# A change to a kernel

A Trainium2 kernel in Tile. Each change is traced through the code before it is run; then its result is given, and at the end why.

## The inputs

From the reference program:

~~~python
D_MODEL = 1024
BATCH = 1
SEQ = 256
DEPTH = 1
D_FF = 2816
EPS = 1e-6
N_HEADS_MLA = 16
QK_NOPE = 64
QK_ROPE = 32
QK_HEAD = QK_NOPE + QK_ROPE
V_HEAD = 64
Q_LORA = 384
KV_LORA = 256
ROPE_BASE = 10000.0
Q_BLOCK = 128
D_INNER = 2 * D_MODEL
SSM_HEAD_DIM = 64
SSM_HEADS = D_INNER // SSM_HEAD_DIM
SSM_GROUPS = 4
D_STATE = 128
CONV_WIDTH = 5
CHUNK = 128
XBC_DIM = D_INNER + 2 * SSM_GROUPS * D_STATE
IN_SPLITS = (Q_LORA, KV_LORA, QK_ROPE, D_INNER, XBC_DIM, SSM_HEADS, SSM_HEADS, D_MODEL, D_MODEL)
IN_DIM = sum(IN_SPLITS)
kernel_name = "hybrid_mla_bissd_macaron_block"
~~~

The reference program's inputs, by name, type and shape:

~~~text
x: float32 [1, 256, 1024]
positions: int32 [1, 256]
ffn1_norm: float32 [1, 1024]
ffn1_w_gate: float32 [1, 1024, 2816]
ffn1_w_up: float32 [1, 1024, 2816]
ffn1_w_down: float32 [1, 2816, 1024]
mix_norm: float32 [1, 1024]
w_in: float32 [1, 1024, 7904]
q_a_norm: float32 [1, 384]
w_q_b: float32 [1, 384, 1536]
kv_a_norm: float32 [1, 256]
w_kv_b: float32 [1, 256, 2048]
q_head_norm: float32 [1, 96]
k_head_norm: float32 [1, 96]
conv_w: float32 [1, 5, 1, 3072]
conv_b: float32 [1, 3072]
a_log_fwd: float32 [1, 32]
a_log_bwd: float32 [1, 32]
dt_bias_fwd: float32 [1, 32]
dt_bias_bwd: float32 [1, 32]
d_skip: float32 [1, 32]
ssm_norm: float32 [1, 2048]
w_attn_branch: float32 [1, 1024, 1024]
w_ssm_branch: float32 [1, 2048, 1024]
w_out: float32 [1, 1024, 1024]
ffn2_norm: float32 [1, 1024]
ffn2_w_gate: float32 [1, 1024, 2816]
ffn2_w_up: float32 [1, 1024, 2816]
ffn2_w_down: float32 [1, 2816, 1024]
~~~

## The kernel

This version passes the check below.

~~~python
from contextlib import ExitStack
import numpy as np
import concourse.bass as bass
import concourse.tile as tile
from concourse import mybir
F32 = mybir.dt.float32
F32R = mybir.dt.float32r
I32 = mybir.dt.int32
AF = mybir.ActivationFunctionType
ALU = mybir.AluOpType
PSUM = bass.MemoryType.PSUM
P = 128
T = 256
DM = 1024
DFF = 2816
KD = DM // P
KF = DFF // P
EPS = 1e-6
RAWB, WB = 4, 4
NMM, NPL, NG = 3, 2, 3
EB, PRB, QKB = 4, 2, 2
PREF = (8, 10, 12, 14, 16, 18)
WPRI = 50
A0, DA = -0.0991, 0.1594
S0, DS, SF = 0.0193, 0.182, 0.896
F0, FS = 0.3821, 0.0646
NH = 16
HD = 96
NOPE = 64
ROPE = 32
HG = 2
NHG = NH // HG
G = 4
CW = 5
RHD = float(np.sqrt(HD))
PI = float(np.float32(np.pi))
V_F1, V_MIX, V_F2, V_QA, V_KVA, V_SSM, V_DSK, V_CW, V_CB = 0, 8, 16, 24, 27, 29, 45, 61, 181
V_N = 205
R_DTB, R_AL, R_GQ, R_GK, R_IF = 0, 64, 128, 224, 320
R_N = 336
C_ID, C_TF, C_TB, C_S1, C_S2 = 0, 128, 256, 384, 448
C_N = 480
def _parts(value, bits, n):
    out = []
    rest = value
    for _ in range(n - 1):
        e = np.floor(np.log2(abs(rest)))
        q = 2.0 ** (e - bits + 1)
        part = np.floor(rest / q) * q
        out.append(float(part))
        rest -= part
    out.append(float(np.float32(rest)))
    return out
def build(ctx, tc, A, out, dbg=None):
    nc = tc.nc
    V, S, TE = nc.vector, nc.scalar, nc.tensor
    dbg = dbg or {}
    def pool(name, bufs=1, **kw):
        return tc.tile_pool(name=name, bufs=bufs, **kw)
    cp = ctx.enter_context(pool("const"))
    rawp = ctx.enter_context(pool("raw", RAWB))
    wp = ctx.enter_context(pool("w", WB))
    xp = ctx.enter_context(pool("x"))
    xnp = ctx.enter_context(pool("xn", 2))
    sm = ctx.enter_context(pool("small", 2))
    def dump(name, ap):
        if name in dbg:
            nc.sync.dma_start(dbg[name], ap)
    def copy(dst, src, scale=1.0):
        S.activation(dst, src, AF.Copy, scale=scale)
    def tt(dst, a, b, op):
        V.tensor_tensor(out=dst, in0=a, in1=b, op=op)
    def stt(dst, a, s, b, op0, op1):
        V.scalar_tensor_tensor(out=dst, in0=a, scalar=s, in1=b, op0=op0, op1=op1)
    def ts(dst, a, s1, s2, op0, op1=None):
        if op1 is None:
            V.tensor_scalar(out=dst, in0=a, scalar1=s1, scalar2=None, op0=op0)
        else:
            V.tensor_scalar(out=dst, in0=a, scalar1=s1, scalar2=s2, op0=op0, op1=op1)
    class Piece:
        def __init__(self, hi, lo):
            self.hi, self.lo = hi, lo
    def wload(src, sizes, pri=WPRI, pl=None):
        o = 0
        res = []
        for s in sizes:
            raw = rawp.tile([P, 1088], F32, tag="raw", name="raw")
            nc.sync.dma_start(raw[:, :s], src[:, o:o + s])
            hi = (pl or wp).tile([P, 1024 if pl else 1088], F32R, tag="whi", name="whi")
            lo = (pl or wp).tile([P, 1024 if pl else 1088], F32R, tag="wlo", name="wlo")
            with tc.high_priority(pri):
                copy(hi[:, :s], raw[:, :s])
                tt(lo[:, :s], raw[:, :s], hi[:, :s], ALU.subtract)
            res.append(Piece(hi, lo))
            o += s
        return res
    def split(hi, lo, src, scale=None):
        if scale is None:
            copy(hi, src)
            tt(lo, src, hi, ALU.subtract)
        else:
            copy(hi, src, scale)
            stt(lo, src, scale, hi, ALU.mult, ALU.subtract)
    def mm3(ps, whi, wlo, xhi, xlo, first, last):
        TE.matmul(ps, whi, xhi, start=first, stop=False)
        TE.matmul(ps, whi, xlo, start=False, stop=False)
        TE.matmul(ps, wlo, xhi, start=False, stop=last)
    def wstat(ps, pieces, xh, xl, k0, first, last):
        ks = [(pc, j) for pc, j0, n in pieces for j in range(j0, j0 + n)]
        for i, (pc, j) in enumerate(ks):
            mm3(ps, pc.hi[:, j * P:(j + 1) * P], pc.lo[:, j * P:(j + 1) * P],
                xh[:, k0 + i], xl[:, k0 + i], first and i == 0, last and i == len(ks) - 1)
    def rsqrt(y, v, n):
        t = sm.tile([P, 8], I32, tag="rs_t", name="rs_t")[:, :n]
        a = sm.tile([P, 8], F32, tag="rs_a", name="rs_a")[:, :n]
        w = sm.tile([P, 8], F32, tag="rs_w", name="rs_w")[:, :n]
        ts(t, v.bitcast(I32), 1, None, ALU.logical_shift_right)
        ts(y.bitcast(I32), t, -1.0, float(0x5F3759DF), ALU.mult, ALU.add)
        ts(w, v, -0.5, None, ALU.mult)
        for _ in range(3):
            tt(a, y, y, ALU.mult)
            tt(a, a, w, ALU.mult)
            stt(y, a, 1.5, y, ALU.add, ALU.mult)
    vec = cp.tile([P, V_N], F32, name="vec")
    row = cp.tile([P, R_N], F32, name="row")
    cst = cp.tile([P, C_N], F32, name="cst")
    x = xp.tile([P, KD, T], F32, name="x")
    nc.scalar.dma_start(vec, A["vec"])
    nc.sync.dma_start(x[:, 0:2], A["xt"][:, 0:2])
    nc.scalar.dma_start(x[:, 2:4], A["xt"][:, 2:4])
    nc.scalar.dma_start(x[:, 4:8], A["xt"][:, 4:8])
    ident = cst[:, C_ID:C_ID + P]
    triF = cst[:, C_TF:C_TF + P]
    triB = cst[:, C_TB:C_TB + P]
    ones = cp.tile([P, P], F32, name="ones")
    V.memset(ones, 1.0)
    halfpi = cp.tile([P, 1], F32, name="halfpi")
    V.memset(halfpi, PI / 2)
    def token_sums(psp, sq, tag):
        ps = psp.tile([P, 512], F32, tag=tag, name="ps_sum")
        for t in range(2):
            TE.matmul(ps[:, t:t + 1], sq[:, t * P:(t + 1) * P], ones[:, 0:1], start=True, stop=True)
        return ps[:, 0:2]
    def token_rows(psp, r, tag):
        dg = sm.tile([P, 2, P], F32, tag="diag", name="diag", bufs=1)
        for t in range(2):
            ts(dg[:, t], ident, r[:, t:t + 1], None, ALU.mult)
        ps = psp.tile([P, 512], F32, tag=tag, name="ps_rows")
        TE.matmul(ps[:, :T], ones, dg.rearrange("p a b -> p (a b)"), start=True, stop=True)
        return ps[:, :T]
    def norm_rows(psp, sq, n, tag):
        v = sm.tile([P, 2], F32, tag="nv", name="nv")
        r = sm.tile([P, 2], F32, tag="nr", name="nr")
        ts(v, token_sums(psp, sq, tag), 1.0 / n, EPS, ALU.mult, ALU.add)
        rsqrt(r, v, 2)
        return token_rows(psp, r, tag)
    def xn_tiles():
        xh = xnp.tile([P, KD, T], F32R, tag="xh", name="xh")
        xl = xnp.tile([P, KD, T], F32R, tag="xl", name="xl")
        return xh, xl
    class Norm:
        def __init__(self, vcol):
            self.xh, self.xl = xn_tiles()
            self.vcol = vcol
            self.acc = sm.tile([P, T], F32, tag="nacc", name="nacc", bufs=1)
            self.n = 0
        def add(self, k):
            self.scale(k)
            self.square(k)
        def scale(self, k):
            g = vec[:, self.vcol + k:self.vcol + k + 1]
            split(self.xh[:, k], self.xl[:, k], x[:, k], g)
        def square(self, k):
            if self.n == 0:
                S.activation(self.acc, x[:, k], AF.Square)
            else:
                sq = sm.tile([P, T], F32, tag="nsq", name="nsq", bufs=1)
                S.activation(sq, x[:, k], AF.Square)
                tt(self.acc, self.acc, sq, ALU.add)
            self.n += 1
        def finish(self, psp, tag):
            R = sm.tile([P, T], F32, tag="R", name="R", bufs=1)
            copy(R, norm_rows(psp, self.acc, DM, tag))
            return R
    def ffn(norm, wgu, wd, after, hook=None):
        with ExitStack() as es:
            hp = es.enter_context(pool("h", reuse_waits="tile"))
            ev = es.enter_context(pool("ev", 3, reuse_waits="tile"))
            ps_mm = es.enter_context(pool("ps_f", 6, space=PSUM, reuse_waits="tile"))
            ps_r = es.enter_context(pool("ps_fr", 2, space=PSUM, reuse_waits="tile"))
            hh = hp.tile([P, KF, T], F32R, name="hh")
            hl = hp.tile([P, KF, T], F32R, name="hl")
            R = None
            for f in range(KF):
                ps = ps_mm.tile([P, 2, T], F32, tag="mm", name="ps_gu")
                if f == 0 and hook:
                    pcs = wload(wgu[f], [512], 0)
                    for k in range(KD):
                        norm.scale(k)
                    pcs += wload(wgu[f, :, 512:2048], [512] * 3, 0)
                    for j in range(2):
                        wstat(ps[:, j], [(pcs[2 * j], 0, 4), (pcs[2 * j + 1], 0, 4)], norm.xh, norm.xl, 0, True, True)
                else:
                    pcs = wload(wgu[f], [1024, 1024])
                    for j in range(2):
                        wstat(ps[:, j], [(pcs[j], 0, KD)], norm.xh, norm.xl, 0, True, True)
                if hook:
                    hook(f)
                if R is None:
                    R = norm.finish(ps_r, "r")
                gu = ev.tile([P, 2, T], F32, tag="gu", name="gu")
                tt(gu, ps, R.unsqueeze(1).to_broadcast([P, 2, T]), ALU.mult)
                sg = ev.tile([P, T], F32, tag="sg", name="sg")
                S.activation(sg, gu[:, 0], AF.Silu)
                tt(sg, sg, gu[:, 1], ALU.mult)
                split(hh[:, f], hl[:, f], sg)
            for d in range(KD):
                ps = ps_mm.tile([P, 2, T], F32, tag="mm", name="ps_d")
                for c in range(2):
                    pcs = wload(wd[d, c], [768, 640])
                    wstat(ps[:, 0], [(pcs[0], 0, 6), (pcs[1], 0, 5)], hh, hl, 11 * c, c == 0, c == 1)
                stt(x[:, d], ps[:, 0], 0.5, x[:, d], ALU.mult, ALU.add)
                after(d)
    CCq = cp.tile([P, 2, ROPE], F32, name="CCq")
    SSq = cp.tile([P, 2, ROPE], F32, name="SSq")
    CCk = cp.tile([P, 2, ROPE], F32, name="CCk")
    SSk = cp.tile([P, 2, ROPE], F32, name="SSk")
    gqk = cp.tile([P, NOPE], F32, name="gqk")
    sel1 = cp.tile([P, 64], F32R, name="sel1")
    sel2 = cp.tile([P, 32], F32R, name="sel2")
    eye = cp.tile([P, P], F32R, name="eye")
    msk4 = cp.tile([P, 4, P], F32R, name="msk4")
    msk = (msk4[:, 2:4], msk4[:, 0:2], msk4[:, 1:3])
    aneg = cp.tile([P, 64], F32, name="aneg")
    def tables():
        H = ROPE // 2
        pos = sm.tile([P, 2], I32, tag="pos", name="pos", bufs=1)
        nc.sync.dma_start(pos, A["pos"])
        nc.sync.dma_start(row, A["row"])
        V.tensor_copy(sel1, cst[:, C_S1:C_S1 + 64])
        V.tensor_copy(sel2, cst[:, C_S2:C_S2 + 32])
        V.tensor_copy(eye, ident)
        ts(msk4[:, 0], ones, 1.0, 2.0 ** 100, ALU.subtract, ALU.mult)
        ts(msk4[:, 1], triB, 1.0, 2.0 ** 100, ALU.subtract, ALU.mult)
        ts(msk4[:, 2], triF, 1.0, 2.0 ** 100, ALU.subtract, ALU.mult)
        ts(msk4[:, 3], ones, 1.0, 2.0 ** 100, ALU.subtract, ALU.mult)
        posf = sm.tile([P, 2], F32, tag="posf", name="posf", bufs=1)
        V.tensor_copy(posf, pos)
        def tmp(name):
            return sm.tile([P, 2, H], F32, tag=name, name=name, bufs=1)
        r, n1, n2, s = tmp("rp_r"), tmp("rp_n1"), tmp("rp_n2"), tmp("rp_s")
        for t in range(2):
            ts(r[:, t], row[:, R_IF:R_IF + H], posf[:, t:t + 1], None, ALU.mult)
        MAGIC = 12582912.0
        big = _parts(2 * np.pi * 2.0 ** 14, 9, 6)
        one = _parts(2 * np.pi, 9, 4)
        ts(n1, r, 1.0 / (2 * np.pi * 2.0 ** 14), MAGIC, ALU.mult, ALU.add)
        ts(n1, n1, MAGIC, None, ALU.subtract)
        for c in big[:3]:
            stt(r, n1, -c, r, ALU.mult, ALU.add)
        ts(n2, r, 1.0 / (2 * np.pi), MAGIC, ALU.mult, ALU.add)
        ts(n2, n2, MAGIC, None, ALU.subtract)
        for c in one[:2]:
            stt(r, n2, -c, r, ALU.mult, ALU.add)
        for c in big[3:]:
            stt(r, n1, -c, r, ALU.mult, ALU.add)
        for c in one[2:]:
            stt(r, n2, -c, r, ALU.mult, ALU.add)
        ts(r, r, -3.1415925, 3.1415925, ALU.max, ALU.min)
        sin, cos = tmp("rp_sin"), tmp("rp_cos")
        S.activation(sin, r, AF.Sin)
        stt(s, r, -1.0, r, ALU.mult, ALU.max)
        S.activation(cos, s, AF.Sin, bias=halfpi, scale=-1.0)
        for CC, SS, g0, f in ((CCq, SSq, R_GQ + NOPE, 1.0), (CCk, SSk, R_GK + NOPE, RHD)):
            g1 = row[:, g0:g0 + H].unsqueeze(1).to_broadcast([P, 2, H])
            g2 = row[:, g0 + H:g0 + 2 * H].unsqueeze(1).to_broadcast([P, 2, H])
            stt(CC[:, :, 0:H], cos, f, g1, ALU.mult, ALU.mult)
            stt(CC[:, :, H:], cos, f, g2, ALU.mult, ALU.mult)
            stt(SS[:, :, 0:H], sin, -f, g2, ALU.mult, ALU.mult)
            stt(SS[:, :, H:], sin, f, g1, ALU.mult, ALU.mult)
        stt(gqk, row[:, R_GQ:R_GQ + NOPE], RHD, row[:, R_GK:R_GK + NOPE], ALU.mult, ALU.mult)
        dump("CCq", CCq)
        dump("SSq", SSq)
    n1 = Norm(V_F1)
    nm = Norm(V_MIX)
    pre_es = ctx.enter_context(ExitStack())
    first, pre = [], []
    def hook(f):
        if f == 0:
            nc.sync.dma_start(cst, A["cst"])
            for k in range(KD):
                n1.square(k)
        elif f == 3:
            tables()
        elif f in PREF:
            c, j = divmod(PREF.index(f), 2)
            if not first:
                pre.append(pre_es.enter_context(pool("pre", len(PREF), side="right")))
            first.extend(wload(A["w_in0"][c, :, 1024 * j:1024 * j + 1024], [1024], 0, pre[0]))
    ffn(n1, A["w_gu1"], A["w_d1"], lambda d: nm.add(d), hook)
    dump("x1", x)
    with ExitStack() as es:
        mp = es.enter_context(pool("mix", reuse_waits="tile"))
        m0_es = es.enter_context(ExitStack())
        m0 = m0_es.enter_context(pool("m0", reuse_waits="tile"))
        ps_mm = es.enter_context(pool("ps_mm", NMM, space=PSUM, reuse_waits="tile"))
        ps_pl = es.enter_context(pool("ps_pl", NPL, space=PSUM, reuse_waits="tile"))
        ps_g = es.enter_context(pool("ps_g", NG, space=PSUM, reuse_waits="tile"))
        def gbank(name):
            return ps_g.tile([P, 512], F32, tag="g", name=name)
        cqh = mp.tile([P, 3, T], F32R, name="cqh")
        cql = mp.tile([P, 3, T], F32R, name="cql")
        ckh = mp.tile([P, 2, T], F32R, name="ckh")
        ckl = mp.tile([P, 2, T], F32R, name="ckl")
        smt = m0.tile([P, 2, P], F32, name="smt")
        R = None
        craw = []
        for c in range(3):
            pcs, first = first[:2], first[2:]
            ps = ps_mm.tile([P, 2, T], F32, tag="mm", name="ps_in0")
            for j in range(2):
                wstat(ps[:, j], [(pcs[j], 0, KD)], nm.xh, nm.xl, 0, True, True)
            if R is None:
                R = nm.finish(ps_g, "g")
            cr = m0.tile([P, 2, T], F32, tag="cr", name="cr", bufs=3)
            tt(cr, ps, R.unsqueeze(1).to_broadcast([P, 2, T]), ALU.mult)
            craw += [cr[:, 0], cr[:, 1]]
        pre_es.close()
        ss = es.enter_context(pool("ssd", reuse_waits="tile", side="right"))
        xh, xl = xn_tiles()
        for k in range(KD):
            xr = m0.tile([P, T], F32, tag="xr", name="xr", bufs=2)
            stt(xr, x[:, k], vec[:, V_MIX + k:V_MIX + k + 1], R, ALU.mult, ALU.mult)
            split(xh[:, k], xl[:, k], xr)
        def latent(src, hi, lo, vcol, n):
            acc = sm.tile([P, T], F32, tag="nacc", name="lacc", bufs=1)
            for i, s in enumerate(src):
                if i == 0:
                    S.activation(acc, s, AF.Square)
                else:
                    sq = sm.tile([P, T], F32, tag="nsq", name="lsq", bufs=1)
                    S.activation(sq, s, AF.Square)
                    tt(acc, acc, sq, ALU.add)
                split(hi[:, i], lo[:, i], s, vec[:, vcol + i:vcol + i + 1])
            v = mp.tile([P, 2], F32, name=f"v_{vcol}", tag=f"v_{vcol}")
            ts(v, token_sums(ps_g, acc, "g"), 1.0 / n, EPS, ALU.mult, ALU.add)
            return v
        vq = latent(craw[0:3], cqh, cql, V_QA, 384.0)
        vk = latent(craw[3:5], ckh, ckl, V_KVA, 256.0)
        rk = mp.tile([P, 2], F32, name="rk")
        rsqrt(rk, vk, 2)
        hc = mp.tile([P, 2, 2], F32, name="hc")
        ts(hc[:, 0], vq, EPS * HD, None, ALU.mult)
        pt = gbank("ps_smt")
        for t in range(2):
            TE.transpose(pt[:, t * P:(t + 1) * P], craw[5][:, t * P:(t + 1) * P], ident)
        copy(smt, pt[:, :T].rearrange("p (a b) -> p a b", a=2))
        kpe = smt[:, :, 64:96]
        H = ROPE // 2
        kr = mp.tile([P, 2, ROPE], F32, name="kr")
        krs = m0.tile([P, 2, ROPE], F32, name="krs")
        kss = mp.tile([P, 2], F32, name="kss")
        tt(krs, kpe, kpe, ALU.mult)
        V.tensor_reduce(out=kss, in_=krs, axis=mybir.AxisListType.X, op=ALU.add)
        tt(kr, kpe, CCk, ALU.mult)
        tt(krs[:, :, 0:H], kpe[:, :, H:], SSk[:, :, 0:H], ALU.mult)
        tt(krs[:, :, H:], kpe[:, :, 0:H], SSk[:, :, H:], ALU.mult)
        tt(kr, kr, krs, ALU.add)
        ts(hc[:, 1], kss, EPS * HD, None, ALU.add)
        u = m0.tile([P, 2, 64], F32, name="dt_u")
        e = m0.tile([P, 2, 64], F32, name="dt_e")
        dt = mp.tile([P, 2, 64], F32, name="dt")
        tt(u, smt[:, :, 0:64], row[:, R_DTB:R_DTB + 64].unsqueeze(1).to_broadcast([P, 2, 64]), ALU.add)
        stt(e, u, -1.0, u, ALU.mult, ALU.max)
        S.activation(e, e, AF.Exp, scale=-1.0)
        S.activation(aneg, row[:, R_AL:R_AL + 64], AF.Exp)
        q = m0.tile([P, 2, 64], F32, name="dt_q")
        ts(q, e, 2.0, None, ALU.add)
        V.reciprocal(out=q, in_=q)
        tt(e, e, q, ALU.mult)
        tt(q, e, e, ALU.mult)
        pl = m0.tile([P, 2, 64], F32, name="dt_p")
        ts(pl, q, 1.0 / 17.0, None, ALU.mult)
        for c in (15.0, 13.0, 11.0, 9.0, 7.0, 5.0, 3.0):
            stt(pl, pl, 1.0 / c, q, ALU.add, ALU.mult)
        stt(pl, pl, 1.0, e, ALU.add, ALU.mult)
        ts(u, u, 0.0, None, ALU.max)
        stt(dt, pl, 2.0, u, ALU.mult, ALU.add)
        da = m0.tile([P, 2, 64], F32, name="da")
        stt(da, dt, -1.0, aneg.unsqueeze(1).to_broadcast([P, 2, 64]), ALU.mult, ALU.mult)
        dump("dt", dt)
        sgt = m0.tile([P, 2, P], F32, name="sgt")
        ts(sgt[:, 0], triF, 1.0, None, ALU.subtract)
        ts(sgt[:, 1], triB, 1.0, None, ALU.subtract)
        pa = gbank("ps_acs")
        for o, c, m in ((0, 0, sgt[:, 0]), (0, 1, triF), (32, 0, triB), (32, 1, sgt[:, 1])):
            TE.matmul(pa[:, c * 64 + o:c * 64 + o + 32], m, da[:, c, o:o + 32], start=True, stop=True)
        acs = mp.tile([P, 2, 64], F32, name="acs")
        V.tensor_copy(acs, pa[:, :P].rearrange("p (a b) -> p a b", a=2))
        nacs = mp.tile([P, 2, 64], F32, name="nacs")
        ts(nacs, acs, -1.0, None, ALU.mult)
        st1 = mp.tile([P, T], F32R, name="st1")
        st2 = mp.tile([P, T], F32R, name="st2")
        dup = m0.tile([P, 2, 2, P], F32, name="dup")
        for c in range(2):
            V.tensor_copy(dup[:, 0, c].rearrange("p (a b) -> p a b", a=2),
                          acs[:, c].unsqueeze(1).to_broadcast([P, 2, 64]))
            o = 32 * (1 - c)
            V.tensor_copy(dup[:, 1, c].rearrange("p (a b) -> p a b", a=4),
                          acs[:, c, o:o + 32].unsqueeze(1).to_broadcast([P, 4, 32]))
        pd = gbank("ps_dup")
        for i in range(2):
            for c in range(2):
                TE.transpose(pd[:, (2 * i + c) * P:(2 * i + c + 1) * P], dup[:, i, c], ident)
        copy(st1, pd[:, 0:T])
        tt(st1[64:128], pd[64:128, 0:T], st1[64:128], ALU.subtract)
        copy(st2, pd[:, T:2 * T])
        tt(st2[32:64], pd[32:64, T:2 * T], st2[32:64], ALU.subtract)
        dump("acs", acs)
        ah, al = xn_tiles()
        mh = mp.tile([P, 8, T], F32R, name="mh")
        ml = mp.tile([P, 8, T], F32R, name="ml")
        mpb = mp.tile([P, 8, T], F32, name="mpb")
        m0_es.close()
        at_es = es.enter_context(ExitStack())
        at = at_es.enter_context(pool("attn", reuse_waits="tile"))
        def in_group(g):
            xz = []
            def pair(c):
                xc = ss.tile([P, 2, T], F32, tag="xz", name="xz", bufs=10)
                xz.append(xc)
                pcs = wload(A["w_in1"][g, c], [1024, 1024])
                ps = ps_mm.tile([P, 2, T], F32, tag="mm", name="ps_in1")
                for j in range(2):
                    wstat(ps[:, j], [(pcs[j], 0, KD)], xh, xl, 0, True, True)
                for j in range(2 if c < 3 else 0):
                    i = 2 * c + j
                    ci = V_CW + (6 * g + i) * CW
                    cb = V_CB + 6 * g + i
                    S.activation(xc[:, j], ps[:, j], AF.Identity, bias=vec[:, cb:cb + 1],
                                 scale=vec[:, ci + 2:ci + 3])
                    for w in (0, 1, 3, 4):
                        s = w - 2
                        a0, a1 = max(0, -s), min(T, T - s)
                        stt(xc[:, j, a0:a1], ps[:, j, a0 + s:a1 + s], vec[:, ci + w:ci + w + 1],
                            xc[:, j, a0:a1], ALU.mult, ALU.add)
                if c >= 3:
                    last = S.activation(xc, ps, AF.Copy)
                if c == 4:
                    with tc.issue_after(last.ins), tc.high_priority():
                        for xc in xz:
                            S.activation(xc, xc, AF.Silu)
            return xz, [lambda c=c: pair(c) for c in range(5)]
        ends = [None, None]
        def attn_group(g):
            st = {}
            def proj():
                qs = at.tile([P, 2, HG * HD], F32, tag="qs", name="qs", bufs=1)
                kv = at.tile([P, 2, HG * P], F32, tag="kv", name="kv", bufs=2)
                (pw,) = wload(A["w_qkv"][g], [3 * HG * HD + 2 * HG * P])
                ko = 3 * HG * HD
                for t in range(2):
                    tk = slice(t * P, (t + 1) * P)
                    ps = gbank("ps_qkv")
                    pq, pk = ps[:, :HG * HD], ps[:, 256:256 + HG * P]
                    for k in range(3):
                        w = slice(k * HG * HD, (k + 1) * HG * HD)
                        TE.matmul(pq, cqh[:, k, tk], pw.hi[:, w], start=k == 0, stop=False)
                        TE.matmul(pq, cqh[:, k, tk], pw.lo[:, w], start=False, stop=False)
                        TE.matmul(pq, cql[:, k, tk], pw.hi[:, w], start=False, stop=k == 2)
                    for k in range(2):
                        w = slice(ko + k * HG * P, ko + (k + 1) * HG * P)
                        TE.matmul(pk, ckh[:, k, tk], pw.hi[:, w], start=k == 0, stop=False)
                        TE.matmul(pk, ckh[:, k, tk], pw.lo[:, w], start=False, stop=False)
                        TE.matmul(pk, ckl[:, k, tk], pw.hi[:, w], start=False, stop=k == 1)
                    copy(qs[:, t], pq)
                    copy(kv[:, t], pk, rk[:, t:t + 1])
                sq = at.tile([P, 512], F32, tag="pr", name="sq", bufs=PRB)[:, :2 * HG * HD].rearrange("p (t h d) -> p t h d", t=2, h=HG)
                v = at.tile([P, 2, 2, HG], F32, tag="hv", name="hv", bufs=2)
                r = at.tile([P, 2, 2, HG], F32, tag="hr", name="hr", bufs=2)
                q4 = qs.rearrange("p t (h d) -> p t h d", h=HG)
                k4 = kv[:, :, 0:HG * NOPE].rearrange("p t (h d) -> p t h d", h=HG)
                S.activation(sq, q4, AF.Square)
                V.tensor_reduce(out=v[:, 0], in_=sq, axis=mybir.AxisListType.X, op=ALU.add)
                S.activation(sq[:, :, :, :NOPE], k4, AF.Square)
                V.tensor_reduce(out=v[:, 1], in_=sq[:, :, :, :NOPE], axis=mybir.AxisListType.X, op=ALU.add)
                tt(v, v, hc.unsqueeze(3).to_broadcast([P, 2, 2, HG]), ALU.add)
                rsqrt(r.rearrange("p a b c -> p (a b c)"), v.rearrange("p a b c -> p (a b c)"), 4 * HG)
                qr = q4[:, :, :, NOPE:]
                m2 = at.tile([P, 2, HG, ROPE], F32, tag="m2", name="m2", bufs=1)
                b = [P, 2, HG, H]
                tt(m2[:, :, :, 0:H], qr[:, :, :, H:], SSq[:, :, 0:H].unsqueeze(2).to_broadcast(b), ALU.mult)
                tt(m2[:, :, :, H:], qr[:, :, :, 0:H], SSq[:, :, H:].unsqueeze(2).to_broadcast(b), ALU.mult)
                tt(qr, qr, CCq.unsqueeze(2).to_broadcast([P, 2, HG, ROPE]), ALU.mult)
                tt(qr, qr, m2, ALU.add)
                ka = at.tile([P, 2, HG, HD], F32, tag="ka", name="ka", bufs=1)
                kn = ka[:, :, :, :NOPE].rearrange("p t h d -> p (t h) d")
                tt(ka[:, :, :, :NOPE], k4, r[:, 1].unsqueeze(3).to_broadcast([P, 2, HG, NOPE]), ALU.mult)
                tt(kn, kn, gqk.unsqueeze(1).to_broadcast([P, 2 * HG, NOPE]), ALU.mult)
                tt(ka[:, :, :, NOPE:], kr.unsqueeze(2).to_broadcast([P, 2, HG, ROPE]),
                   r[:, 1].unsqueeze(3).to_broadcast([P, 2, HG, ROPE]), ALU.mult)
                rs = r[:, 0]
                st.update(qs=qs, kv=kv, ka=ka, rs=rs)
            def head(h):
                qs, kv, ka, rs = st["qs"], st["kv"], st["ka"], st["rs"]
                pt = gbank("ps_qkT")
                for t in range(2):
                    TE.transpose(pt[:HD, t * P:(t + 1) * P], qs[:, t, h * HD:(h + 1) * HD], ident)
                    TE.transpose(pt[:HD, T + t * P:T + (t + 1) * P], ka[:, t, h], ident)
                qk = at.tile([P, 512], F32, tag="qk", name="qk", bufs=QKB)
                copy(qk[:HD], pt[:HD])
                sc = gbank("ps_sc")
                for t in range(2):
                    TE.matmul(sc[:, t * T:(t + 1) * T], qk[:HD, t * P:(t + 1) * P], qk[:HD, T:2 * T],
                              start=True, stop=True)
                mx = at.tile([P, 2], F32, tag="mx", name="mx", bufs=2)
                V.tensor_reduce(out=mx, in_=sc.rearrange("p (t k) -> p t k", t=2),
                                axis=mybir.AxisListType.X, op=ALU.max)
                stt(mx, mx, -1.0, rs[:, :, h], ALU.mult, ALU.mult)
                pr = at.tile([P, 512], F32, tag="pr", name="pr", bufs=PRB).rearrange("p (a b) -> p a b", a=2)
                sm_ = at.tile([P, 2], F32, tag="sme", name="sme", bufs=2)
                for t in range(2):
                    ends[0] = S.activation(pr[:, t], sc[:, t * T:(t + 1) * T], AF.Exp, bias=mx[:, t:t + 1],
                                 scale=rs[:, t, h:h + 1], accum_out=sm_[:, t:t + 1])
                V.reciprocal(out=sm_, in_=sm_)
                for t in range(2):
                    ts(pr[:, t], pr[:, t], sm_[:, t:t + 1], None, ALU.mult)
                pp = gbank("ps_pT")
                for t in range(2):
                    for kt in range(2):
                        TE.transpose(pp[:, kt * T + t * P:kt * T + (t + 1) * P],
                                     pr[:, t, kt * P:(kt + 1) * P], ident)
                pT = at.tile([P, 2, T], F32, tag="pT", name="pT", bufs=2)
                copy(pT, pp.rearrange("p (a b) -> p a b", a=2))
                st[h] = pT
                if h % 2:
                    po = gbank("ps_o")
                    for kt in range(2):
                        for j in range(2):
                            hh_ = h - 1 + j
                            TE.matmul(po[64 * j:64 * j + 64, :T],
                                      kv[:, kt, HG * NOPE + hh_ * 64:HG * NOPE + (hh_ + 1) * 64],
                                      st[hh_][:, kt], start=kt == 0, stop=kt == 1)
                    i = g * HG // 2 + h // 2
                    split(ah[:, i], al[:, i], po[:, :T])
            return [proj] + [lambda h=h: head(h) for h in range(HG)]
        def ssd_group(g, xz):
            st = {}
            def start():
                BT, CT = xz[0][:, 0], xz[0][:, 1]
                pc = gbank("ps_cb")
                for c in range(2):
                    TE.matmul(pc[:, c * T:(c + 1) * T], BT[:, c * P:(c + 1) * P], CT, start=True, stop=True)
                cb = ss.tile([P, 4, P], F32, tag="cb", name="cb", bufs=1)
                copy(cb, pc.rearrange("p (a b) -> p a b", a=4))
                cb = (cb[:, 0:2], cb[:, 2:4], cb[:, 0:4:3])
                st["cb"] = cb
                for c in range(2):
                    px = gbank("ps_xT")
                    for i in range(4):
                        TE.transpose(px[:, i * P:(i + 1) * P], xz[1 + i // 2][:, i % 2, c * P:(c + 1) * P], ident)
                    for d in range(2):
                        xd = ss.tile([P, 8, 64], F32, tag="xd", name="xd", bufs=4)
                        o = 32 * d + 8 * g
                        tt(xd, px.rearrange("p (h d) -> p h d", h=8),
                           dt[:, c, o:o + 8].unsqueeze(2).to_broadcast([P, 8, 64]), ALU.mult)
                        st[c, d] = xd
                st["y"] = ss.tile([P, 4, T], F32, tag="yg", name="yg", bufs=1)
            def pair(p):
                cb = st["cb"]
                M = []
                for i in range(3):
                    pp = ps_pl.tile([P, 2, T], F32, tag="pl", name="ps_pl")
                    E = ss.tile([P, 2, T], F32, tag="E", name="E", bufs=EB)
                    for j in range(2):
                        h = 8 * g + 2 * p + j
                        lh = sel1[:, 32 * i + h:32 * i + h + 1] if i < 2 else sel2[:, h:h + 1]
                        TE.matmul(pp[:, j], eye, msk[i], start=True, stop=False)
                        TE.matmul(pp[:, j], lh.to_broadcast([P, P]), st1 if i < 2 else st2, start=False, stop=True)
                    for j in range(2):
                        h = 8 * g + 2 * p + j
                        if i < 2:
                            o = 32 * i + h
                            ends[1] = S.activation(E[:, j], pp[:, j], AF.Exp, bias=nacs[:, i, o:o + 1])
                        else:
                            S.activation(E[:, j, 0:P], pp[:, j, 0:P], AF.Exp, bias=nacs[:, 0, 32 + h:33 + h])
                            ends[1] = S.activation(E[:, j, P:T], pp[:, j, P:T], AF.Exp, bias=nacs[:, 1, h:h + 1])
                    E4 = E.rearrange("p j (a b) -> p j a b", a=2)
                    tt(E4, E4, cb[i].unsqueeze(1).to_broadcast([P, 2, 2, P]), ALU.mult)
                    M.append(E)
                py = gbank("ps_y")
                plan = ((0, 0, 0, 0, T), (1, 1, 1, 0, T), (0, 1, 2, 0, P), (1, 0, 2, P, T))
                for n, (c, d, i, a, b) in enumerate(plan):
                    for j in range(2):
                        hh_ = 2 * p + j
                        TE.matmul(py[64 * j:64 * j + 64, a:b], st[c, d][:, hh_], M[i][:, j, a:b],
                                  start=n == 0, stop=n == 3)
                y = st["y"][:, p]
                dc = V_DSK + 4 * g + p
                stt(y, xz[1 + p // 2][:, p % 2], vec[:, dc:dc + 1], py[:, :T], ALU.mult, ALU.add)
                tt(y, y, xz[3 + p // 2][:, p % 2], ALU.mult)
            def finish():
                y = st["y"]
                sq = [ss.tile([P, 2, T], F32, tag="E", name="ysq", bufs=EB) for _ in range(2)]
                for i in range(2):
                    S.activation(sq[i], y[:, 2 * i:2 * i + 2], AF.Square)
                tt(sq[0], sq[0], sq[1], ALU.add)
                tt(sq[0][:, 0], sq[0][:, 0], sq[0][:, 1], ALU.add)
                pr = norm_rows(ps_g, sq[0][:, 0], 512.0, "g")
                for i in range(4):
                    sc = V_SSM + 4 * g + i
                    stt(y[:, i], y[:, i], vec[:, sc:sc + 1], pr, ALU.mult, ALU.mult)
                o = 4 * (g % 2)
                split(mh[:, o:o + 4], ml[:, o:o + 4], y)
                dump(f"m{g}", y)
            return [start] + [lambda p=p: pair(p) for p in range(4)] + [finish]
        def branch(b, c):
            pcs = wload(A["w_sb"][b, c], [1024, 1024])
            ps = ps_mm.tile([P, 2, T], F32, tag="mm", name="ps_sb")
            for j in range(2):
                wstat(ps[:, j], [(pcs[j], 0, 8)], mh, ml, 0, True, True)
            d = mpb[:, 2 * c:2 * c + 2]
            if b == 0:
                copy(d, ps)
            else:
                tt(d, d, ps, ALU.add)
        xz, units = in_group(0)
        for u_ in units:
            u_()
        gt = [None] * 8
        def gates(c):
            gt[c] = ss.tile([P, 2, T], F32, tag="xz", name="gt", bufs=10)
            pcs = wload(A["w_in2"][c], [1024, 1024])
            ps = ps_mm.tile([P, 2, T], F32, tag="mm", name="ps_gt")
            for j in range(2):
                wstat(ps[:, j], [(pcs[j], 0, KD)], xh, xl, 0, True, True)
            copy(gt[c], ps)
        plan = []
        def put(key, unit):
            plan.append((key, len(plan), unit))
        heads = [u_ for g in range(NHG) for u_ in attn_group(g)]
        for i, u_ in enumerate(heads):
            put(A0 + DA * i, u_)
        for g in range(G):
            for i, u_ in enumerate(ssd_group(g, xz)):
                put(g + (S0 + DS * i if i < 5 else SF), u_)
            if g + 1 < G:
                xz, fill = in_group(g + 1)
                if g == 2:
                    fill = fill + [lambda c=c: branch(0, c) for c in range(4)]
            else:
                fill = [lambda c=c: gates(c) for c in range(8)]
            for i, u_ in enumerate(fill):
                put(g + F0 + FS * i / len(fill), u_)
        for _, _, u_ in sorted(plan, key=lambda z: z[:2]):
            u_()
        with tc.issue_after(ends[0].ins), tc.issue_after(ends[1].ins):
            for c in range(8):
                S.activation(gt[c], gt[c], AF.Sigmoid)
        for c in range(4):
            pcs = wload(A["w_ab"][c], [1024, 1024])
            ps = ps_mm.tile([P, 2, T], F32, tag="mm", name="ps_ab")
            for j in range(2):
                wstat(ps[:, j], [(pcs[j], 0, 8)], ah, al, 0, True, True)
            tt(gt[c], ps, gt[c], ALU.mult)
        oh, ol = xn_tiles()
        for c in range(4):
            branch(1, c)
            for d in range(2 * c, 2 * c + 2):
                tmp = mpb[:, d]
                tt(tmp, tmp, gt[4 + d // 2][:, d % 2], ALU.mult)
                tt(tmp, tmp, gt[d // 2][:, d % 2], ALU.add)
                split(oh[:, d], ol[:, d], tmp)
        dump("mg", mpb)
        n2 = Norm(V_F2)
        for c in range(4):
            pcs = wload(A["w_o"][c], [1024, 1024])
            ps = ps_mm.tile([P, 2, T], F32, tag="mm", name="ps_o2")
            for j in range(2):
                wstat(ps[:, j], [(pcs[j], 0, 8)], oh, ol, 0, True, True)
            for j in range(2):
                d = 2 * c + j
                tt(x[:, d], x[:, d], ps[:, j], ALU.add)
                n2.add(d)
    ffn(n2, A["w_gu2"], A["w_d2"], lambda d: nc.sync.dma_start(out[:, d], x[:, d]))
def _tiles(w):
    k, m = w.shape
    return w.reshape(k // P, P, m // P, P).transpose(2, 1, 0, 3)
def _pairs(t):
    n, p, k, m = t.shape
    return np.ascontiguousarray(t.reshape(n // 2, 2, p, k, m).transpose(0, 2, 1, 3, 4)).reshape(n // 2, p, 2 * k * m)
def _cols(v):
    return np.asarray(v).reshape(-1, P).T
def _constants():
    k = np.arange(P)[:, None]
    l = np.arange(P)[None, :]
    tf = (k <= l).astype(np.float32)
    tb = (k >= l).astype(np.float32)
    c = np.zeros((P, C_N), np.float32)
    c[:, C_ID:C_ID + P] = np.eye(P)
    c[:, C_TF:C_TF + P] = tf
    c[:, C_TB:C_TB + P] = tb
    for i in range(64):
        c[i, C_S1 + i] = c[64 + i, C_S1 + i] = 1.0
    for i in range(32):
        c[i, C_S2 + i] = c[32 + i, C_S2 + i] = 1.0
    return c
def prepare(inputs):
    I = {k: np.asarray(v) for k, v in inputs.items()}
    w = {k: v[0] for k, v in I.items() if k not in ("x", "positions")}
    B = {}
    B["xt"] = I["x"][0].reshape(T, KD, P).transpose(2, 1, 0)
    B["pos"] = I["positions"][0].reshape(2, P).T
    for n in (1, 2):
        gt, ut = _tiles(w[f"ffn{n}_w_gate"]), _tiles(w[f"ffn{n}_w_up"])
        B[f"w_gu{n}"] = np.stack([gt, ut], 2).reshape(KF, P, 2 * DM)
        dn = _tiles(w[f"ffn{n}_w_down"])
        B[f"w_d{n}"] = dn.reshape(KD, P, 2, 11 * P).transpose(0, 2, 1, 3)
    win = w["w_in"]
    oq, okv, ope = 0, 384, 640
    oz = 672
    ox = oz + 2048
    ob, oc = ox + 2048, ox + 2048 + 512
    odt = ox + 3072
    ogt = odt + 64
    small = np.concatenate([win[:, odt:odt + 64], win[:, ope:ope + 32],
                            np.zeros((DM, 32), win.dtype)], 1)
    B["w_in0"] = _pairs(_tiles(np.concatenate([win[:, :640], small], 1)))
    grp, cidx = [], []
    for g in range(G):
        b, c = np.arange(ob + g * P, ob + g * P + P), np.arange(oc + g * P, oc + g * P + P)
        xs, zs = np.arange(ox + g * 512, ox + g * 512 + 512), np.arange(oz + g * 512, oz + g * 512 + 512)
        grp.append(_pairs(_tiles(win[:, np.concatenate([b, c, xs, zs])])))
        cidx.append(np.concatenate([b, c, xs]) - ox)
    B["w_in1"] = np.stack(grp)
    cidx = np.concatenate(cidx)
    B["w_in2"] = _pairs(_tiles(win[:, ogt:ogt + 2 * DM]))
    wq = w["w_q_b"].reshape(3, P, NHG, HG * HD).transpose(2, 1, 0, 3).reshape(NHG, P, 3 * HG * HD)
    wkv = w["w_kv_b"].reshape(2, P, NHG, HG, 2, 64).transpose(2, 1, 0, 4, 3, 5).reshape(NHG, P, 2 * HG * P)
    B["w_qkv"] = np.concatenate([wq, wkv], 2)
    B["w_ab"] = _pairs(_tiles(w["w_attn_branch"]))
    sb = w["w_ssm_branch"]
    B["w_sb"] = np.stack([_pairs(_tiles(sb[:1024])), _pairs(_tiles(sb[1024:]))])
    B["w_o"] = _pairs(_tiles(w["w_out"]))
    v = [_cols(w["ffn1_norm"]), _cols(w["mix_norm"]), _cols(w["ffn2_norm"]), _cols(w["q_a_norm"]),
         _cols(w["kv_a_norm"]), _cols(w["ssm_norm"]), _cols(np.repeat(w["d_skip"], 64))]
    cw = w["conv_w"][:, 0, :][:, cidx].reshape(CW, 24, P).transpose(2, 1, 0).reshape(P, 24 * CW)
    v += [cw, _cols(w["conv_b"][cidx])]
    B["vec"] = np.concatenate(v, 1)
    inv = (1.0 / (np.float32(10000.0) ** (np.arange(0, ROPE, 2, dtype=np.float32) / np.float32(ROPE)))).astype(np.float32)
    r = np.concatenate([w["dt_bias_fwd"], w["dt_bias_bwd"], w["a_log_fwd"], w["a_log_bwd"],
                        w["q_head_norm"], w["k_head_norm"], inv])
    B["row"] = np.broadcast_to(r, (P, R_N))
    B["cst"] = _constants()
    return {k: np.ascontiguousarray(a) for k, a in B.items()}
def kernel(**inputs):
    import concourse.bacc as bacc
    from concourse.bass_utils import run_bass_kernel_spmd
    B = prepare(inputs)
    nc = bacc.Bacc("TRN2", target_bir_lowering=False, num_devices=1)
    A = {k: nc.dram_tensor(f"in_{k}", a.shape, mybir.dt.from_np(a.dtype), kind="ExternalInput").ap()
         for k, a in B.items()}
    o = nc.dram_tensor("out_0", (P, KD, T), F32, kind="ExternalOutput").ap()
    with tile.TileContext(nc) as tc:
        with ExitStack() as ctx:
            build(ctx, tc, A, o)
    r = run_bass_kernel_spmd(nc, [{f"in_{k}": a for k, a in B.items()}], core_ids=[0])
    y = r.results[0]["out_0"]
    return np.ascontiguousarray(y.transpose(2, 1, 0)).reshape(1, T, DM)
~~~

## The check

Each version is built for the chip and then run in the instruction-level simulator with its race detector on. The run must end, and the outputs must be finite and agree with the reference within bounds. A version can fail by a data race, a semaphore race, a deadlock, NaN or inf, wrong values, a read of memory that it has not written, or a refusal by the build. The simulator fills memory that was never written with NaN and refuses most reads of bytes that still belong to an earlier tile. Tile gives a tile its slot at its first write; tiles of one tag take their slots in the order in which the code first writes them, while other ready work may be reordered; a deadlock over slots is found when the kernel is built. The race detector takes semaphore waits and drains, with what follows from them, as order. Queue order serves between TensorE's matmuls and transposes, except in the row-tile case below; on another engine it does not order a compute instruction's write after an earlier compute instruction's read, whatever the distance. It also counts as data races, when nothing orders them, two engines on one PSUM bank and 32-partition quadrant, reads included; two matmuls from different row tiles of one tiling mode into one bank and quadrant; and two Pool instructions in which different Q7 cores both read or both write the same 16 partitions, the cores being counted from each operand's start partition. A wait on an engine's compute instruction covers its earlier compute instructions. Most reads of SBUF or PSUM bytes last written under another tensor's name are refused, padding included.

## Change 1, to the kernel above

~~~diff
--- before.py
+++ after.py
@@ -17,8 +17,9 @@
 KF = DFF // P
 EPS = 1e-6
 RAWB, WB = 4, 4
-NMM, NPL, NG = 3, 2, 3
+NMM, NG = 3, 5
 EB, PRB, QKB = 4, 2, 2
+RB = 3
 PREF = (8, 10, 12, 14, 16, 18)
 WPRI = 50
 A0, DA = -0.0991, 0.1594
@@ -38,8 +39,8 @@
 V_N = 205
 R_DTB, R_AL, R_GQ, R_GK, R_IF = 0, 64, 128, 224, 320
 R_N = 336
-C_ID, C_TF, C_TB, C_S1, C_S2 = 0, 128, 256, 384, 448
-C_N = 480
+C_ID, C_TF, C_TB = 0, 128, 256
+C_N = 384
 def _parts(value, bits, n):
     out = []
     rest = value
@@ -84,10 +85,10 @@
         o = 0
         res = []
         for s in sizes:
-            raw = rawp.tile([P, 1088], F32, tag="raw", name="raw")
+            raw = rawp.tile([P, 1024], F32, tag="raw", name="raw")
             nc.sync.dma_start(raw[:, :s], src[:, o:o + s])
-            hi = (pl or wp).tile([P, 1024 if pl else 1088], F32R, tag="whi", name="whi")
-            lo = (pl or wp).tile([P, 1024 if pl else 1088], F32R, tag="wlo", name="wlo")
+            hi = (pl or wp).tile([P, 1024], F32R, tag="whi", name="whi")
+            lo = (pl or wp).tile([P, 1024], F32R, tag="wlo", name="wlo")
             with tc.high_priority(pri):
                 copy(hi[:, :s], raw[:, :s])
                 tt(lo[:, :s], raw[:, :s], hi[:, :s], ALU.subtract)
@@ -226,24 +227,13 @@
     CCk = cp.tile([P, 2, ROPE], F32, name="CCk")
     SSk = cp.tile([P, 2, ROPE], F32, name="SSk")
     gqk = cp.tile([P, NOPE], F32, name="gqk")
-    sel1 = cp.tile([P, 64], F32R, name="sel1")
-    sel2 = cp.tile([P, 32], F32R, name="sel2")
-    eye = cp.tile([P, P], F32R, name="eye")
-    msk4 = cp.tile([P, 4, P], F32R, name="msk4")
-    msk = (msk4[:, 2:4], msk4[:, 0:2], msk4[:, 1:3])
+    scr = tc.dram_tile([32, 2, T], F32, name="scr")
     aneg = cp.tile([P, 64], F32, name="aneg")
     def tables():
         H = ROPE // 2
         pos = sm.tile([P, 2], I32, tag="pos", name="pos", bufs=1)
         nc.sync.dma_start(pos, A["pos"])
         nc.sync.dma_start(row, A["row"])
-        V.tensor_copy(sel1, cst[:, C_S1:C_S1 + 64])
-        V.tensor_copy(sel2, cst[:, C_S2:C_S2 + 32])
-        V.tensor_copy(eye, ident)
-        ts(msk4[:, 0], ones, 1.0, 2.0 ** 100, ALU.subtract, ALU.mult)
-        ts(msk4[:, 1], triB, 1.0, 2.0 ** 100, ALU.subtract, ALU.mult)
-        ts(msk4[:, 2], triF, 1.0, 2.0 ** 100, ALU.subtract, ALU.mult)
-        ts(msk4[:, 3], ones, 1.0, 2.0 ** 100, ALU.subtract, ALU.mult)
         posf = sm.tile([P, 2], F32, tag="posf", name="posf", bufs=1)
         V.tensor_copy(posf, pos)
         def tmp(name):
@@ -304,7 +294,6 @@
         m0_es = es.enter_context(ExitStack())
         m0 = m0_es.enter_context(pool("m0", reuse_waits="tile"))
         ps_mm = es.enter_context(pool("ps_mm", NMM, space=PSUM, reuse_waits="tile"))
-        ps_pl = es.enter_context(pool("ps_pl", NPL, space=PSUM, reuse_waits="tile"))
         ps_g = es.enter_context(pool("ps_g", NG, space=PSUM, reuse_waits="tile"))
         def gbank(name):
             return ps_g.tile([P, 512], F32, tag="g", name=name)
@@ -399,23 +388,15 @@
         V.tensor_copy(acs, pa[:, :P].rearrange("p (a b) -> p a b", a=2))
         nacs = mp.tile([P, 2, 64], F32, name="nacs")
         ts(nacs, acs, -1.0, None, ALU.mult)
-        st1 = mp.tile([P, T], F32R, name="st1")
-        st2 = mp.tile([P, T], F32R, name="st2")
-        dup = m0.tile([P, 2, 2, P], F32, name="dup")
+        dup = m0.tile([P, 2, 2, 64], F32, name="dup")
+        V.tensor_copy(dup, acs.unsqueeze(2).to_broadcast([P, 2, 2, 64]))
+        pd = gbank("ps_dup")
         for c in range(2):
-            V.tensor_copy(dup[:, 0, c].rearrange("p (a b) -> p a b", a=2),
-                          acs[:, c].unsqueeze(1).to_broadcast([P, 2, 64]))
-            o = 32 * (1 - c)
-            V.tensor_copy(dup[:, 1, c].rearrange("p (a b) -> p a b", a=4),
-                          acs[:, c, o:o + 32].unsqueeze(1).to_broadcast([P, 4, 32]))
-        pd = gbank("ps_dup")
-        for i in range(2):
-            for c in range(2):
-                TE.transpose(pd[:, (2 * i + c) * P:(2 * i + c + 1) * P], dup[:, i, c], ident)
-        copy(st1, pd[:, 0:T])
-        tt(st1[64:128], pd[64:128, 0:T], st1[64:128], ALU.subtract)
-        copy(st2, pd[:, T:2 * T])
-        tt(st2[32:64], pd[32:64, T:2 * T], st2[32:64], ALU.subtract)
+            TE.transpose(pd[:, c * P:(c + 1) * P], dup[:, c].rearrange("p a b -> p (a b)"), ident)
+        acsT = m0.tile([P, T], F32, name="acsT")
+        copy(acsT[0:64], pd[0:64, 0:T])
+        for d in range(2):
+            nc.scalar.dma_start(scr[:, d], acsT[32 * d:32 * d + 32])
         dump("acs", acs)
         ah, al = xn_tiles()
         mh = mp.tile([P, 8, T], F32R, name="mh")
@@ -457,8 +438,7 @@
             def proj():
                 qs = at.tile([P, 2, HG * HD], F32, tag="qs", name="qs", bufs=1)
                 kv = at.tile([P, 2, HG * P], F32, tag="kv", name="kv", bufs=2)
-                (pw,) = wload(A["w_qkv"][g], [3 * HG * HD + 2 * HG * P])
-                ko = 3 * HG * HD
+                pw, pv = wload(A["w_qkv"][g], [3 * HG * HD, 2 * HG * P])
                 for t in range(2):
                     tk = slice(t * P, (t + 1) * P)
                     ps = gbank("ps_qkv")
@@ -469,10 +449,10 @@
                         TE.matmul(pq, cqh[:, k, tk], pw.lo[:, w], start=False, stop=False)
                         TE.matmul(pq, cql[:, k, tk], pw.hi[:, w], start=False, stop=k == 2)
                     for k in range(2):
-                        w = slice(ko + k * HG * P, ko + (k + 1) * HG * P)
-                        TE.matmul(pk, ckh[:, k, tk], pw.hi[:, w], start=k == 0, stop=False)
-                        TE.matmul(pk, ckh[:, k, tk], pw.lo[:, w], start=False, stop=False)
-                        TE.matmul(pk, ckl[:, k, tk], pw.hi[:, w], start=False, stop=k == 1)
+                        w = slice(k * HG * P, (k + 1) * HG * P)
+                        TE.matmul(pk, ckh[:, k, tk], pv.hi[:, w], start=k == 0, stop=False)
+                        TE.matmul(pk, ckh[:, k, tk], pv.lo[:, w], start=False, stop=False)
+                        TE.matmul(pk, ckl[:, k, tk], pv.hi[:, w], start=False, stop=k == 1)
                     copy(qs[:, t], pq)
                     copy(kv[:, t], pk, rk[:, t:t + 1])
                 sq = at.tile([P, 512], F32, tag="pr", name="sq", bufs=PRB)[:, :2 * HG * HD].rearrange("p (t h d) -> p t h d", t=2, h=HG)
@@ -551,10 +531,12 @@
                 pc = gbank("ps_cb")
                 for c in range(2):
                     TE.matmul(pc[:, c * T:(c + 1) * T], BT[:, c * P:(c + 1) * P], CT, start=True, stop=True)
-                cb = ss.tile([P, 4, P], F32, tag="cb", name="cb", bufs=1)
-                copy(cb, pc.rearrange("p (a b) -> p a b", a=4))
-                cb = (cb[:, 0:2], cb[:, 2:4], cb[:, 0:4:3])
-                st["cb"] = cb
+                cb = ss.tile([P, 6, P], F32, tag="cb", name="cb", bufs=1)
+                pc4 = pc.rearrange("p (a b) -> p a b", a=4)
+                copy(cb[:, 1:3], pc4[:, 1:3])
+                for i, j, m in ((0, 0, triF), (3, 3, triB), (4, 0, triB), (5, 3, triF)):
+                    tt(cb[:, i], pc4[:, j], m, ALU.mult)
+                st["cb"] = cb.rearrange("p a b -> p (a b)")
                 for c in range(2):
                     px = gbank("ps_xT")
                     for i in range(4):
@@ -569,31 +551,26 @@
             def pair(p):
                 cb = st["cb"]
                 M = []
-                for i in range(3):
-                    pp = ps_pl.tile([P, 2, T], F32, tag="pl", name="ps_pl")
-                    E = ss.tile([P, 2, T], F32, tag="E", name="E", bufs=EB)
-                    for j in range(2):
-                        h = 8 * g + 2 * p + j
-                        lh = sel1[:, 32 * i + h:32 * i + h + 1] if i < 2 else sel2[:, h:h + 1]
-                        TE.matmul(pp[:, j], eye, msk[i], start=True, stop=False)
-                        TE.matmul(pp[:, j], lh.to_broadcast([P, P]), st1 if i < 2 else st2, start=False, stop=True)
-                    for j in range(2):
-                        h = 8 * g + 2 * p + j
-                        if i < 2:
-                            o = 32 * i + h
-                            ends[1] = S.activation(E[:, j], pp[:, j], AF.Exp, bias=nacs[:, i, o:o + 1])
-                        else:
-                            S.activation(E[:, j, 0:P], pp[:, j, 0:P], AF.Exp, bias=nacs[:, 0, 32 + h:33 + h])
-                            ends[1] = S.activation(E[:, j, P:T], pp[:, j, P:T], AF.Exp, bias=nacs[:, 1, h:h + 1])
-                    E4 = E.rearrange("p j (a b) -> p j a b", a=2)
-                    tt(E4, E4, cb[i].unsqueeze(1).to_broadcast([P, 2, 2, P]), ALU.mult)
+                for j in range(2):
+                    h = 8 * g + 2 * p + j
+                    o = 32 + h
+                    rows = ss.tile([P, 2, T], F32, tag="rows", name="rows", bufs=RB)
+                    nc.sync.dma_start(rows, scr[h].unsqueeze(0).to_broadcast([P, 2, T]))
+                    E = ss.tile([P, 3 * T], F32, tag="E", name="E", bufs=EB)
+                    for a, b, d, t0, c, w in ((0, T, 0, 0, 0, h), (T, 2 * T, 1, 0, 1, o),
+                                              (2 * T, 2 * T + P, 1, 0, 0, o), (2 * T + P, 3 * T, 0, P, 1, h)):
+                        nc.gpsimd.tensor_scalar(out=E[:, a:b], in0=rows[:, d, t0:t0 + b - a],
+                                                scalar1=nacs[:, c, w:w + 1], scalar2=0.0,
+                                                op0=ALU.add, op1=ALU.min)
+                    ends[1] = S.activation(E, E, AF.Exp)
+                    tt(E, E, cb, ALU.mult)
                     M.append(E)
                 py = gbank("ps_y")
                 plan = ((0, 0, 0, 0, T), (1, 1, 1, 0, T), (0, 1, 2, 0, P), (1, 0, 2, P, T))
                 for n, (c, d, i, a, b) in enumerate(plan):
                     for j in range(2):
                         hh_ = 2 * p + j
-                        TE.matmul(py[64 * j:64 * j + 64, a:b], st[c, d][:, hh_], M[i][:, j, a:b],
+                        TE.matmul(py[64 * j:64 * j + 64, a:b], st[c, d][:, hh_], M[j][:, i * T + a:i * T + b],
                                   start=n == 0, stop=n == 3)
                 y = st["y"][:, p]
                 dc = V_DSK + 4 * g + p
@@ -601,12 +578,12 @@
                 tt(y, y, xz[3 + p // 2][:, p % 2], ALU.mult)
             def finish():
                 y = st["y"]
-                sq = [ss.tile([P, 2, T], F32, tag="E", name="ysq", bufs=EB) for _ in range(2)]
+                sq = [ss.tile([P, 3 * T], F32, tag="E", name="ysq", bufs=EB)[:, 0:2 * T] for _ in range(2)]
                 for i in range(2):
-                    S.activation(sq[i], y[:, 2 * i:2 * i + 2], AF.Square)
+                    S.activation(sq[i], y[:, 2 * i:2 * i + 2].rearrange("p a b -> p (a b)"), AF.Square)
                 tt(sq[0], sq[0], sq[1], ALU.add)
-                tt(sq[0][:, 0], sq[0][:, 0], sq[0][:, 1], ALU.add)
-                pr = norm_rows(ps_g, sq[0][:, 0], 512.0, "g")
+                tt(sq[0][:, 0:T], sq[0][:, 0:T], sq[0][:, T:], ALU.add)
+                pr = norm_rows(ps_g, sq[0][:, 0:T], 512.0, "g")
                 for i in range(4):
                     sc = V_SSM + 4 * g + i
                     stt(y[:, i], y[:, i], vec[:, sc:sc + 1], pr, ALU.mult, ALU.mult)
@@ -700,10 +677,6 @@
     c[:, C_ID:C_ID + P] = np.eye(P)
     c[:, C_TF:C_TF + P] = tf
     c[:, C_TB:C_TB + P] = tb
-    for i in range(64):
-        c[i, C_S1 + i] = c[64 + i, C_S1 + i] = 1.0
-    for i in range(32):
-        c[i, C_S2 + i] = c[32 + i, C_S2 + i] = 1.0
     return c
 def prepare(inputs):
     I = {k: np.asarray(v) for k, v in inputs.items()}
~~~

### Trace

**Step 1, the hunks.**
- Constants: `NPL` goes, `NG` 3→5, `RB = 3` is new, and `C_N` goes 480→384.
- `wload`: raw, hi and lo tiles are 1024 wide instead of 1088.
- `sel1`, `sel2`, `eye`, `msk4` and `msk` go. `scr`, a DRAM tile [32, 2, T], arrives.
- Pool `ps_pl` goes.
- `st1` and `st2` go. `dup` becomes [P,2,2,64], `acsT` is new, and two scalar-queue DMAs write `scr`.
- `proj`: two weight pieces, `pw` and `pv`.
- `start`: `cb` has six blocks with the triangles multiplied in.
- `pair`: one E of 3T per head, a `rows` DMA, four Pool `tensor_scalar`, one Exp, one multiply, and new matmul slices.
- `finish`: flat `ysq` slices.
- `_constants`: selector columns go.

**Step 2, removed names.** Does anything still read `C_S1`, `sel1`, `eye`, `msk`, `st1` or `ps_pl`? Their readers were in `tables`, the dup block, `pair` and `_constants`, and all are deleted. `ones`, `triF` and `triB` remain, in `cst` columns 128 to 383, which fit 384. `A["cst"]` takes its shape from the new array.

**Step 3, weights.** The largest `wload` piece was 3·192+2·256 = 1088. It is now [576, 512], with source offsets 0 and 576. For `pk`, k=0 reads `pv` 0:256 and k=1 reads 256:512, matching the old `ko + k*256`. For `pq`, k=2 reads 384:576 of `pw`. Every other caller passes at most 1024. Two pieces are live per unit against WB = 4, as in `pair(c)` of `in_group`, so the slots suffice.

**Step 4, PSUM.** `ps_mm` 3 + `ps_g` 5 = 8 banks. The ffn pools, 6 + 2, live in their own scope.

**Step 5, `acsT`.** `acs.unsqueeze(2).to_broadcast([P,2,2,64])` puts `acs[:, c]` twice in each `dup[:, c]`. The transpose sends column 64a+b to PSUM partition 64a+b, so partitions 0..63 of `pd[:, c*P:(c+1)*P]` hold acs for directions 0 and 1, 32 heads each. `copy(acsT[0:64], pd[0:64, 0:T])` writes exactly the partitions that the DMAs read: 0:32 for d=0 and 32:64 for d=1. Rows 64:128 are never read. `scr[:, 0]` and `scr[:, 1]` together cover all of `scr`.

**Step 6, order through DRAM.** `scr` is written from the scalar queue and read from the sync queue. The Trainium skill says two DMAs are ordered only by a wait on the first one's completion semaphore. Who emits that wait? `scr` comes from `tc.dram_tile`, a tracked tile, so its reads depend on both writes. The body of `dram_tile` is not printed. `acsT` lives in `m0`, closed soon after; its release depends on all its accessors, DMA reads included, so any `attn` tile on its bytes waits.

**Step 7, `rows`.** `scr[h]` is [2, T], and `unsqueeze(0).to_broadcast([P,2,T])` repeats the source at step 0. A DMA source may repeat. Dim 0 of the destination is the 128 partitions and the last dim is contiguous. h runs from 0 (g=0, p=0, j=0) to 24+6+1 = 31, within 32.

**Step 8, exponent segments for h.** 0:T uses d=0 with `nacs[:,0,h]`, the old i=0 bias. T:2T uses d=1 with `nacs[:,1,32+h]`, the old i=1. 2T:2T+P uses d=1, tokens 0:P, `nacs[:,0,32+h]`. 2T+P:3T uses d=0, tokens P:T, `nacs[:,1,h]`. The last two are the old i=2. The four fill all 768 columns.

Can `min 0` change a kept value? Forward acs falls with token: chunk 0 holds −Σ_{k>l} da, which is positive, and chunk 1 holds Σ_{k≤l} da, which is negative. For l≥k, A_l−A_k ≤ 0. Backward acs rises with token and is kept for l≤k, again ≤ 0. The clip touches only rounding there. Masked entries become exp(≤0), finite, times an exact 0, so no inf·0 appears.

**Step 9, `cb`.** The old masks were i=0 (triF, full), i=1 (full, triB), i=2 (triB, triF), over pc blocks (0,1), (2,3), (0,3). The new blocks are 0 = pc0·triF, 1 = pc1, 2 = pc2, 3 = pc3·triB, 4 = pc0·triB and 5 = pc3·triF. All six are written before `tt(E, E, cb, ALU.mult)`, and they line up with the E segments. ScalarE and VectorE both read the bank of `pc`; Tile serializes two engines on one bank. Each multiply takes one PSUM input and one SBUF input, which is legal.

**Step 10, matmuls.** The plan reads i=0 at 0:256, i=1 at 256:512, i=2 with a=0 at 512:640, and i=2 with a=128 at 640:768 of `M[j]`. Start falls at n=0 over all of 0:T in each 64-partition half. The halves are in different quadrants, so neither start clears the other's bits. Both operands are F32.

**Step 11, Pool legality.** Input `rows`, output E and scalar `nacs` are all SBUF F32, so no PSUM is touched. All start at partition 0, so core k always serves the same 16 partitions and the race rule about different cores is not met. Exp reads E only after the four Pool writes, a cross-engine dependency that Tile waits on. Each E slot's earlier matmul reads are covered by its release. The DVE multiply has both inputs starting in quadrant 0, so the mixed-quadrant hang does not arise.

**Step 12, slots.** A pair holds two E tiles of EB = 4. `finish` takes two more after the last pair, whose matmuls can complete. `rows` tiles die after the Pool reads. No cycle appears. In `finish`, `sq[0]` is 512 wide, so `[:, T:]` is T wide.

**Step 13, space.** Bytes per partition, each tile rounded up to 32.
- Base: const 832+1344+1536+512+32+1024+256+256 = 5792; raw 16384; w 32768; x 8192; xn 32768; small 192+1024+128+3072+64+768 = 5248. Sum 101152.
- mix: 6144+4096+64+32+32+256+32+3·512+24576 = 36768.
- attn: 1536+4096+4096+128+512+1536+4096+128+4096 = 20224.
- ssd: 20480+3072+8192+4096+12288+6144 = 54272.

The total is 212416. The limit is about 212,800, leaving about 400 bytes. It fits, though narrowly. The m0 phase needs 15104 in place of 20224. The first ffn needs 101152+45056+9216+49152 = 204576.

**Step 14, `ends`.** `ends[1]` is still a ScalarE activation, so the `issue_after` blocks keep their engine.

**Step 15, weighing.** No fault was found. Indices, masks and signs agree with the old form. What remains is the margin of about 400 bytes, a possible H if the builder reserves more. The riskiest new access is the sync-queue read of `scr[h]`, closed by `scr = tc.dram_tile(...)`, which makes it a tracked dependency. The forecast is a pass.

Verdict before the run: it passes the check (chance of passing: 85 in 100).

### Result

The version passed the check.

## Why change 1 passed

A near version produced NaN or inf:

~~~text
NonfiniteError: dt.float32@ps_pl_3386_set:[[512, 128], [1, 256]]_acted has 7914 nonfinite elements, 24.151611328125%
~~~

From that version to this one (the hunks that bear on the fault; 13 others are left out):

~~~diff
--- before.py
+++ after.py
@@ -559,17 +551,19 @@
             def pair(p):
                 cb = st["cb"]
-                E = ss.tile([P, 2, 3 * T], F32, tag="E", name="E", bufs=EB)
+                M = []
                 for j in range(2):
                     h = 8 * g + 2 * p + j
-                    pp = ps_pl.tile([P, 2, T], F32, tag="pl", name="ps_pl")
-                    TE.matmul(pp.rearrange("p a b -> p (a b)"), sel[0:64, h:h + 1].to_broadcast([64, P]),
-                              srow[0:64].rearrange("p a b -> p (a b)"), start=True, stop=True)
                     o = 32 + h
-                    S.activation(E[:, j, 0:T], pp[:, 0], AF.Exp, bias=nacs[:, 0, h:h + 1])
-                    S.activation(E[:, j, T:2 * T], pp[:, 1], AF.Exp, bias=nacs[:, 1, o:o + 1])
-                    S.activation(E[:, j, 2 * T:2 * T + P], pp[:, 1, 0:P], AF.Exp, bias=nacs[:, 0, o:o + 1])
-                    ends[1] = S.activation(E[:, j, 2 * T + P:], pp[:, 0, P:T], AF.Exp, bias=nacs[:, 1, h:h + 1])
-                    stt(E[:, j], E[:, j], 1.0, cb, ALU.min, ALU.mult)
-                M = [E[:, :, i * T:(i + 1) * T] for i in range(3)]
+                    rows = ss.tile([P, 2, T], F32, tag="rows", name="rows", bufs=RB)
+                    nc.sync.dma_start(rows, scr[h].unsqueeze(0).to_broadcast([P, 2, T]))
+                    E = ss.tile([P, 3 * T], F32, tag="E", name="E", bufs=EB)
+                    for a, b, d, t0, c, w in ((0, T, 0, 0, 0, h), (T, 2 * T, 1, 0, 1, o),
+                                              (2 * T, 2 * T + P, 1, 0, 0, o), (2 * T + P, 3 * T, 0, P, 1, h)):
+                        nc.gpsimd.tensor_scalar(out=E[:, a:b], in0=rows[:, d, t0:t0 + b - a],
+                                                scalar1=nacs[:, c, w:w + 1], scalar2=0.0,
+                                                op0=ALU.add, op1=ALU.min)
+                    ends[1] = S.activation(E, E, AF.Exp)
+                    tt(E, E, cb, ALU.mult)
+                    M.append(E)
                 py = gbank("ps_y")
                 plan = ((0, 0, 0, 0, T), (1, 1, 1, 0, T), (0, 1, 2, 0, P), (1, 0, 2, P, T))
~~~

The change drops the −2^100 masks that the old kernel added in PSUM before Exp (`TE.matmul(pp[:, j], eye, msk[i], start=True, stop=False)`). Masked positions are now cancelled only by zeros in `cb`, after Exp. There the difference of cumulative sums is positive and can exceed what fp32 exp holds. The line that keeps it finite is the Pool op, with `scalar2=0.0` and `op0=ALU.add, op1=ALU.min`, ahead of `S.activation(E, E, AF.Exp)`. Kept positions have exponents of at most 0, so the clip changes nothing there beyond rounding.

The near version ran `S.activation(E[:, j, 0:T], pp[:, 0], AF.Exp, bias=nacs[:, 0, h:h + 1])` on unclipped sums and clipped afterwards with `stt(E[:, j], E[:, j], 1.0, cb, ALU.min, ALU.mult)`. The message names an activation result from `ps_pl` with pattern `[[512, 128], [1, 256]]`: 128 × 256 = 32768 elements, and 7914 of them are 24.15%. That matches one of the two whole-T Exps of a head; it does not say whether it read `pp[:, 0]` or `pp[:, 1]`.

The later min would likely have turned inf into 1, so the outputs might have been finite (not run). The deciding rule comes from the check and the message: a nonfinite activation result on the way fails, even if a later instruction would clip it.

The trace in hindsight. The forecast was right. Step 8 decided it: kept exponents are at most 0, and "Masked entries become exp(≤0), finite", which is what the near version lacked at its Exp. One statement was false, without effect on the verdict: step 2 places `ones` with `triF` and `triB` in `cst` columns 128 to 383, but `ones` is its own tile, filled by `V.memset(ones, 1.0)`; only `triF` and `triB` lie in those columns. The space sum recounts to 101152 + 36768 + 20224 + 54272 = 212416, which is about 400 under the limit of about 212,800, and the build accepted it. Step 6 rests on the body of `tc.dram_tile`, which is not printed. The pass settles for the checker that the `scr` writes are ordered before the `rows` reads, and settles nothing about the chip.

To carry over. When an additive mask before Exp is replaced by a multiplicative mask after it, check that the exponent at masked positions is bounded before Exp, since a clip after Exp leaves an intermediate inf that this check refuses.
